# A sixth projection unit interleaved with the index-score matmuls in the input-projection phase

A Trainium2 kernel in raw Bass, reviewed for correctness before it was run.

## The reference

~~~python
import math
import jax, jax.numpy as jnp
from jax import lax
import numpy as np
D_MODEL = 1024
BATCH = 1
SEQ = 1024
DEPTH = 1
DEC_BATCH = 1
DEC_SEQ = 32
PAST_LEN = 1024
CHUNK = 64
Q_BLOCK = 128
HEAD_DIM = 64
FOX_HEADS = 8
DSA_HEADS = 8
DSA_KV_HEADS = 2
IDX_HEADS = 4
IDX_DIM = 64
IDX_TOPK_MAX = 256
ROPE_THETA = 500000.0
ROT_DIM = HEAD_DIM // 4
FOX_WIDTH = FOX_HEADS * HEAD_DIM
DSA_WIDTH = DSA_HEADS * HEAD_DIM
DSA_KV_WIDTH = DSA_KV_HEADS * HEAD_DIM
MIX_WIDTH = FOX_WIDTH + DSA_WIDTH
D_FF = -(-8 * D_MODEL // (3 * 256)) * 256
ALPHA = (2 * DEPTH) ** 0.25
BETA = (8 * DEPTH) ** -0.25
LN_EPS = 1e-5
FORGET_BIAS_INIT = 3.0
IN_SIZES = (FOX_WIDTH, FOX_WIDTH, FOX_WIDTH, FOX_HEADS,
            DSA_WIDTH, DSA_KV_WIDTH, DSA_KV_WIDTH, IDX_HEADS * IDX_DIM, IDX_DIM, IDX_HEADS)
IN_WIDTH = sum(IN_SIZES)
IN_VALUE_PARTS = (2, 6)
kernel_name = "fox_dsa_hybrid_stream_step"
def layer_norm(x, g, b):
    xf = x.astype(jnp.float32)
    mu = jnp.mean(xf, -1, keepdims=True)
    var = jnp.mean(jnp.square(xf - mu), -1, keepdims=True)
    return ((xf - mu) * lax.rsqrt(var + LN_EPS) * g + b).astype(x.dtype)
def rope_tables(positions):
    half = ROT_DIM // 2
    inv_freq = ROPE_THETA ** (-jnp.arange(half, dtype=jnp.float32) * 2.0 / ROT_DIM)
    ang = positions.astype(jnp.float32)[:, None] * inv_freq[None, :]
    return jnp.cos(ang), jnp.sin(ang)
def partial_rope(x, cos, sin):
    half = ROT_DIM // 2
    x1, x2 = x[..., :half], x[..., half:ROT_DIM]
    cos = cos.astype(x.dtype)
    sin = sin.astype(x.dtype)
    return jnp.concatenate([x1 * cos - x2 * sin, x2 * cos + x1 * sin, x[..., ROT_DIM:]], axis=-1)
def project_inputs(x, positions, w_in, b_forget):
    B, S, _ = x.shape
    points, acc = [], 0
    for size in IN_SIZES[:-1]:
        acc += size
        points.append(acc)
    fq, fk, fv, ff, dq, dk, dv, iq, ik, iw = jnp.split(x @ w_in, points, axis=-1)
    cos, sin = rope_tables(positions)
    c4, s4 = cos[None, :, None, :], sin[None, :, None, :]
    fox_q = fq.reshape(B, S, FOX_HEADS, HEAD_DIM)
    fox_k = fk.reshape(B, S, FOX_HEADS, HEAD_DIM)
    fox_v = fv.reshape(B, S, FOX_HEADS, HEAD_DIM)
    fox_logf = jax.nn.log_sigmoid((ff + b_forget).astype(jnp.float32))
    dsa_q = partial_rope(dq.reshape(B, S, DSA_HEADS, HEAD_DIM), c4, s4)
    dsa_k = partial_rope(dk.reshape(B, S, DSA_KV_HEADS, HEAD_DIM), c4, s4)
    dsa_v = dv.reshape(B, S, DSA_KV_HEADS, HEAD_DIM)
    idx_q = partial_rope(iq.reshape(B, S, IDX_HEADS, IDX_DIM), c4, s4)
    idx_k = partial_rope(ik, cos[None], sin[None])
    return fox_q, fox_k, fox_v, fox_logf, dsa_q, dsa_k, dsa_v, idx_q, idx_k, iw
def fox_prompt(q, k, v, logf):
    B, S, H, Dh = q.shape
    ct = jnp.cumsum(logf, axis=1).transpose(0, 2, 1)
    kpos = jnp.arange(S)
    scale = Dh ** -0.5
    def block(i):
        start = i * Q_BLOCK
        qb = lax.dynamic_slice_in_dim(q, start, Q_BLOCK, axis=1)
        cq = lax.dynamic_slice_in_dim(ct, start, Q_BLOCK, axis=2)
        s = jnp.einsum('bqhd,bshd->bhqs', qb, k).astype(jnp.float32) * scale
        s = s + cq[..., None] - ct[:, :, None, :]
        qpos = start + jnp.arange(Q_BLOCK)
        s = jnp.where(kpos[None, :] <= qpos[:, None], s, -jnp.inf)
        p = jax.nn.softmax(s, axis=-1).astype(v.dtype)
        return jnp.einsum('bhqs,bshd->bqhd', p, v)
    out = lax.map(block, jnp.arange(S // Q_BLOCK))
    return jnp.moveaxis(out, 0, 1).reshape(B, S, H * Dh)
def fox_sample(q, k_new, v_new, lf_new, k_past, v_past, lf_past):
    B, T, H, Dh = q.shape
    P = k_past.shape[1]
    k = jnp.concatenate([k_past, k_new], axis=1)
    v = jnp.concatenate([v_past, v_new], axis=1)
    lp = lf_past.astype(jnp.float32)
    d_past = lax.cumsum(lp, axis=1, reverse=True) - lp
    c_new = jnp.cumsum(lf_new.astype(jnp.float32), axis=1)
    key_bias = jnp.concatenate([d_past, -c_new], axis=1)
    s = jnp.einsum('bqhd,bshd->bhqs', q, k).astype(jnp.float32) * Dh ** -0.5
    s = s + c_new.transpose(0, 2, 1)[..., None] + key_bias.transpose(0, 2, 1)[:, :, None, :]
    kpos = jnp.arange(P + T)
    qpos = P + jnp.arange(T)
    s = jnp.where(kpos[None, :] <= qpos[:, None], s, -jnp.inf)
    p = jax.nn.softmax(s, axis=-1).astype(v.dtype)
    return jnp.einsum('bhqs,bshd->bqhd', p, v).reshape(B, T, H * Dh)
def gathered_attention(q, k, v, idx, valid):
    B, Q, H, Dh = q.shape
    KVH = k.shape[2]
    gather = jax.vmap(lambda t, i: t[i])
    ks = gather(k, idx)
    vs = gather(v, idx)
    qg = q.reshape(B, Q, KVH, H // KVH, Dh)
    s = jnp.einsum('bqhgd,bqnhd->bqhgn', qg, ks).astype(jnp.float32) * Dh ** -0.5
    s = jnp.where(valid[:, :, None, None, :], s, -jnp.inf)
    p = jax.nn.softmax(s, axis=-1).astype(v.dtype)
    return jnp.einsum('bqhgn,bqnhd->bqhgd', p, vs).reshape(B, Q, H * Dh)
def dsa_select_attend(q, iq, iw, q_pos, k, v, ik, k_pos, top_k):
    logits = jnp.einsum('bqhd,bsd->bqhs', iq, ik)
    score = jnp.einsum('bqh,bqhs->bqs', iw, jax.nn.relu(logits)).astype(jnp.float32)
    q_chunk = q_pos // CHUNK
    adm = (k_pos[None, :] // CHUNK) <= q_chunk[:, None]
    score = jnp.where(adm[None], score, -jnp.inf)
    _, idx = lax.top_k(score, top_k)
    valid = (k_pos[idx] // CHUNK) <= q_chunk[None, :, None]
    return gathered_attention(q, k, v, idx, valid)
def dsa_prompt(q, iq, iw, k, v, ik, top_k):
    B, S = q.shape[:2]
    kpos = jnp.arange(S)
    def block(i):
        start = i * Q_BLOCK
        sl = lambda t: lax.dynamic_slice_in_dim(t, start, Q_BLOCK, axis=1)
        return dsa_select_attend(sl(q), sl(iq), sl(iw), start + jnp.arange(Q_BLOCK), k, v, ik, kpos, top_k)
    out = lax.map(block, jnp.arange(S // Q_BLOCK))
    return jnp.moveaxis(out, 0, 1).reshape(B, S, -1)
def post_sublayers(x, mix, ln1_g, ln1_b, w_gate, w_up, w_down, ln2_g, ln2_b):
    h = layer_norm(ALPHA * x + mix, ln1_g, ln1_b)
    f = (jax.nn.silu(h @ w_gate) * (h @ w_up)) @ w_down
    return layer_norm(ALPHA * h + f, ln2_g, ln2_b)
def setup_inputs(seed: int = 0) -> dict:
    key = jax.random.key(seed)
    ks = jax.random.split(key, 20)
    f32 = jnp.float32
    n = lambda k, s: jax.random.normal(k, s, f32)
    x_prompt = n(ks[0], (BATCH, SEQ, D_MODEL))
    x_sample = n(ks[1], (DEC_BATCH, DEC_SEQ, D_MODEL))
    cache_fox_k = n(ks[2], (DEPTH, DEC_BATCH, PAST_LEN, FOX_HEADS, HEAD_DIM))
    cache_fox_v = n(ks[3], (DEPTH, DEC_BATCH, PAST_LEN, FOX_HEADS, HEAD_DIM)) * BETA
    cache_fox_logf = jax.nn.log_sigmoid(FORGET_BIAS_INIT + n(ks[4], (DEPTH, DEC_BATCH, PAST_LEN, FOX_HEADS)))
    cache_dsa_k = n(ks[5], (DEPTH, DEC_BATCH, PAST_LEN, DSA_KV_HEADS, HEAD_DIM))
    cache_dsa_v = n(ks[6], (DEPTH, DEC_BATCH, PAST_LEN, DSA_KV_HEADS, HEAD_DIM)) * BETA
    cache_idx_k = n(ks[7], (DEPTH, DEC_BATCH, PAST_LEN, IDX_DIM))
    col_scale = jnp.concatenate([jnp.full((sz,), BETA if i in IN_VALUE_PARTS else 1.0, f32)
                                 for i, sz in enumerate(IN_SIZES)])
    w_in = n(ks[8], (DEPTH, D_MODEL, IN_WIDTH)) * D_MODEL ** -0.5 * col_scale
    b_forget = FORGET_BIAS_INIT + 0.5 * n(ks[9], (DEPTH, FOX_HEADS))
    w_out = n(ks[10], (DEPTH, MIX_WIDTH, D_MODEL)) * MIX_WIDTH ** -0.5 * BETA
    ln1_g = 1.0 + 0.05 * n(ks[11], (DEPTH, D_MODEL))
    ln1_b = 0.02 * n(ks[12], (DEPTH, D_MODEL))
    w_gate = n(ks[13], (DEPTH, D_MODEL, D_FF)) * D_MODEL ** -0.5
    w_up = n(ks[14], (DEPTH, D_MODEL, D_FF)) * D_MODEL ** -0.5 * BETA
    w_down = n(ks[15], (DEPTH, D_FF, D_MODEL)) * D_FF ** -0.5 * BETA
    ln2_g = 1.0 + 0.05 * n(ks[16], (DEPTH, D_MODEL))
    ln2_b = 0.02 * n(ks[17], (DEPTH, D_MODEL))
    return {"x_prompt": x_prompt, "x_sample": x_sample,
            "cache_fox_k": cache_fox_k, "cache_fox_v": cache_fox_v, "cache_fox_logf": cache_fox_logf,
            "cache_dsa_k": cache_dsa_k, "cache_dsa_v": cache_dsa_v, "cache_idx_k": cache_idx_k,
            "w_in": w_in, "b_forget": b_forget, "w_out": w_out, "ln1_g": ln1_g, "ln1_b": ln1_b,
            "w_gate": w_gate, "w_up": w_up, "w_down": w_down, "ln2_g": ln2_g, "ln2_b": ln2_b}
def reference(x_prompt, x_sample, cache_fox_k, cache_fox_v, cache_fox_logf, cache_dsa_k, cache_dsa_v,
              cache_idx_k, w_in, b_forget, w_out, ln1_g, ln1_b, w_gate, w_up, w_down, ln2_g, ln2_b):
    S = x_prompt.shape[1]
    T = x_sample.shape[1]
    P = cache_fox_k.shape[2]
    topk_prompt = min(IDX_TOPK_MAX, S // 4)
    topk_sample = min(IDX_TOPK_MAX, (P + T) // 4)
    pos_p = jnp.arange(S)
    pos_s = P + jnp.arange(T)
    kpos_s = jnp.arange(P + T)
    yp, ys = x_prompt, x_sample
    p_st = [[] for _ in range(6)]
    s_st = [[] for _ in range(6)]
    for l in range(DEPTH):
        fq, fk, fv, flf, dq, dk, dv, iq, ik, iw = project_inputs(yp, pos_p, w_in[l], b_forget[l])
        fox_o = fox_prompt(fq, fk, fv, flf)
        dsa_o = dsa_prompt(dq, iq, iw, dk, dv, ik, topk_prompt)
        mix = jnp.concatenate([fox_o, dsa_o], axis=-1) @ w_out[l]
        yp = post_sublayers(yp, mix, ln1_g[l], ln1_b[l], w_gate[l], w_up[l], w_down[l], ln2_g[l], ln2_b[l])
        for lst, arr in zip(p_st, (fk, fv, flf, dk, dv, ik)):
            lst.append(arr)
        gq, gk, gv, glf, eq, ek, ev, jq, jk, jw = project_inputs(ys, pos_s, w_in[l], b_forget[l])
        fox_s = fox_sample(gq, gk, gv, glf, cache_fox_k[l], cache_fox_v[l], cache_fox_logf[l])
        k_all = jnp.concatenate([cache_dsa_k[l], ek], axis=1)
        v_all = jnp.concatenate([cache_dsa_v[l], ev], axis=1)
        ik_all = jnp.concatenate([cache_idx_k[l], jk], axis=1)
        dsa_s = dsa_select_attend(eq, jq, jw, pos_s, k_all, v_all, ik_all, kpos_s, topk_sample)
        mix_s = jnp.concatenate([fox_s, dsa_s], axis=-1) @ w_out[l]
        ys = post_sublayers(ys, mix_s, ln1_g[l], ln1_b[l], w_gate[l], w_up[l], w_down[l], ln2_g[l], ln2_b[l])
        for lst, arr in zip(s_st, (gk, gv, glf, ek, ev, jk)):
            lst.append(arr)
    p_fox_k, p_fox_v, p_fox_logf, p_dsa_k, p_dsa_v, p_idx_k = [jnp.stack(a, axis=0) for a in p_st]
    s_fox_k, s_fox_v, s_fox_logf, s_dsa_k, s_dsa_v, s_idx_k = [jnp.stack(a, axis=0) for a in s_st]
    return (yp, ys, p_fox_k, p_fox_v, p_fox_logf, p_dsa_k, p_dsa_v, p_idx_k,
            s_fox_k, s_fox_v, s_fox_logf, s_dsa_k, s_dsa_v, s_idx_k)
_drawn_inputs = setup_inputs
def setup_inputs(seed=0):
    import zlib
    import numpy as np
    out = dict(_drawn_inputs(seed))
    spreads = {}
    factors = {'cache_fox_k': 2.694,
     'cache_fox_logf': 8.0,
     'cache_dsa_k': 3.407,
     'cache_idx_k': 3.069,
     'ln1_b': 2.841,
     'ln2_b': 2.88}
    for name, (base, spread) in spreads.items():
        noise = np.random.default_rng([zlib.crc32(name.encode()), seed]).standard_normal(out[name].shape)
        drawn = base * np.exp(spread * noise) if base else spread * noise
        out[name] = __import__('jax').numpy.asarray(drawn.astype(out[name].dtype))
    for name, factor in factors.items():
        out[name] = (out[name] * factor).astype(out[name].dtype)
    return out
~~~

## The kernel before

This version passed the check below.

Parts that the change does not touch are left out, as marked.

~~~python
import concourse.bass as bass
from concourse import mybir
F32 = mybir.dt.float32
F32R = mybir.dt.float32r
BF16 = mybir.dt.bfloat16
FP16 = mybir.dt.float16
I32 = mybir.dt.int32
I8 = mybir.dt.int8
I16 = mybir.dt.int16
U16 = mybir.dt.uint16
ALU = mybir.AluOpType
ACT = mybir.ActivationFunctionType
P = 128
D = 1024
KD = D // P
SEQ, NEW, PAST = 1024, 32, 1024
ROWS = SEQ + NEW
NT = SEQ // P
TILES = [(t, t * P, P) for t in range(NT)] + [(NT, SEQ, NEW)]
KEYS_S = PAST + NEW
HD = 64
FOX_H, DSA_H, KV_H, IDX_H = 8, 8, 2, 4
ROT = HD // 4
HALF = ROT // 2
CHUNK = 64
TOPK = 256
D_FF = -(-8 * D // (3 * 256)) * 256
ALPHA = 2.0 ** 0.25
LN_EPS = 1e-5
SCALE = HD ** -0.5
BIG = 1e30
LOWEST = -3e38
C_FQ, C_FK, C_FV = 0, 512, 1024
C_FF = 1536
C_DQ = C_FF + FOX_H
C_DK = C_DQ + DSA_H * HD
C_DV = C_DK + KV_H * HD
C_IQ = C_DV + KV_H * HD
C_IK = C_IQ + IDX_H * HD
C_IW = C_IK + HD
IN_WIDTH = C_IW + IDX_H
TC = ROWS // 3
NCH = 3
SEG = []
# ... lines 45 to 49 left out
SCORES = _at + KEYS_S
NSEG = len(SEG)
ON_DVE = [(3, 2), (4, 0)]
ON_ACT = [(6,), (5, 1)]
COL = {j: i for i, j in enumerate(j for part in range(2) for j in ON_DVE[part] + ON_ACT[part])}
SETS = [slice(0, 3), slice(3, NSEG)]
ACT_COLS = [slice(2, 3), slice(5, 7)]
N_ACT = sum(len(x) for x in ON_ACT)
BITS = 16
# ... lines 59 to 71 left out
def build(nc, d):
# ... lines 73 to 100 left out
    c["scale_rows"] = nc.dram_tensor("scale_rows", (2 * NT * KV_H, BH * P), F32, kind="Internal").ap()
    c["loaded"] = [nc.alloc_semaphore(f"loaded{i}") for i in range(NT + 1)]
    c["loaded_at"] = [0] * (NT + 1)
    d["down_a"] = nc.dram_tensor("down_a", (7, NB, P, 4 * P), F32, kind="Internal").ap()
    d["down_w"] = nc.dram_tensor("down_w", (4, NB, P, 4 * P), F32, kind="Internal").ap()
    d["kept"] = nc.dram_tensor("kept_rows", (4, P, D), F32, kind="Internal").ap()
    for name in ("stacked_even", "stacked_odd", "kb_loaded0", "c_done", "bias_stored", "lf_loaded"):
        c[name] = nc.alloc_semaphore("fox_" + name)
    project(nc, d, c)
    c["loaded_at"] = [x + 48 * (k < KD) for k, x in enumerate(c["loaded_at"])]
    for name in ("dsa_k_loaded", "wo_hi_done", "wo_lo_done", "mT_hi_done", "mT_lo_done"):
        c[name] = nc.alloc_semaphore(name)
    fox(nc, d, c)
    dsa(nc, d, c)
    c["loaded_at"] = [x + (48, 48, 48, 32, 32, 16, 16, 16, 16)[i] for i, x in enumerate(c["loaded_at"])]
    mix_and_ffn(nc, d, c)
IX = (IDX_H + 1) * HD
GROUPS = [("ix", [(C_IQ, IX + IDX_H), (C_FF, FOX_H)], False),
          ("dq", [(C_DQ, 256)], False), ("fv", [(C_FV, 256)], False),
          ("dq", [(C_DQ + 256, 256)], False), ("fv", [(C_FV + 256, 256)], False),
          ("dkv", [(C_DK, 256)], False),
          ("fk", [(C_FK, 256)], True), ("fk", [(C_FK + 256, 256)], True),
          ("fq", [(C_FQ, 256)], True), ("fq", [(C_FQ + 256, 256)], True)]
NG = len(GROUPS)
FK = [g[0] for g in GROUPS].index("fk")
FILLS = 5
IX_GAP = 3
TOGETHER = 4
X_PARTS = [slice(0, TOGETHER * P), slice(TOGETHER * P, ROWS)]
def width(g):
    return sum(n for _, n in GROUPS[g][1])
UNITS = []
for _g, (_name, _, _tr) in enumerate(GROUPS):
    if _tr:
        UNITS += [(_g, _m, _c) for _m in range(2) for _c in range(NCH)]
    else:
        UNITS += [(_g, _t, None) for _t in range(NT + 1)]
OF_GROUP = [[u for u, x in enumerate(UNITS) if x[0] == g] for g in range(NG)]
ROPED = [u for u, x in enumerate(UNITS) if GROUPS[x[0]][0] in ("ix", "dq", "dkv")]
STAGED = [u for u, x in enumerate(UNITS) if GROUPS[x[0]][0] != "ix"]
TRANS = [u for u, x in enumerate(UNITS) if GROUPS[x[0]][2]]
NSTAGE = 4
def stack_even(sp, c, c_, to):
    lower, upper, cols = slice(0, HD), slice(HD, P), slice(0, SEQ)
    q, k_hi, k_lo = to
    sp.dma_start(f32(q[lower, cols]), f32(c["qT_hi"][lower, c_, cols])).then_inc(c["stacked_even"], 16)
    sp.dma_start(f32(q[upper, cols]), f32(c["qT_lo"][lower, c_, cols])).then_inc(c["stacked_even"], 16)
    for part in (lower, upper):
        sp.dma_start(f32(k_hi[part, cols]), f32(c["kT_hi"][lower, c_, cols])).then_inc(c["stacked_even"], 16)
        sp.dma_start(f32(k_lo[part, cols]), f32(c["kT_lo"][lower, c_, cols])).then_inc(c["stacked_even"], 16)
def stack_odd(sp, c, c_):
    lower, upper, cols = slice(0, HD), slice(HD, P), slice(0, SEQ)
    for to, of in (("qT_hi", "qT_lo"), ("kT_hi", "kT_hi"), ("kT_lo", "kT_lo")):
        sp.dma_start(f32(c[to][lower, c_, cols]), f32(c[of][upper, c_, cols])).then_inc(c["stacked_odd"], 16)
def project(nc, d, c):
    from contextlib import ExitStack
    with ExitStack() as ctx:
        def sem(name):
            return ctx.enter_context(nc.semaphore(name))
        tr, rest, end = c["t_region"], c["rest"], c["end"]
        pl = Places(nc, rest, end)
        x_hi = pl("x_hi", [P, KD, ROWS], F32R)
        x_lo = pl("x_lo", [P, KD, ROWS], F32R)
        first = Places(nc, pl.at, pl.at + 4 * KD * 256)
        w_hi = [pl(f"w_hi{s}", [P, KD, 256], F32R) for s in range(2)]
        second = Places(nc, pl.at, pl.at + 4 * KD * 256)
        w_lo = [pl(f"w_lo{s}", [P, KD, 256], F32R) for s in range(2)]
        third = Places(nc, pl.at, pl.at + 4 * KD * 256)
        w_raw = pl("w_raw", [P, KD, 256], F32)
        c["stack0"] = [first("stack0_q", [P, SEQ], F32R), first("stack0_k_hi", [P, SEQ], F32R),
                       second("stack0_k_lo", [P, SEQ], F32R)]
        ones = Places(nc, second.at, second.end)("ones", [FOX_H, SEQ], F32)
        c["key_bias0"] = second("key_bias0", [P, SEQ], F32)
        negc = third("negc", [FOX_H, SEQ], F32)
        lf_past = c["lf_past"] = third("lf_past", [FOX_H, PAST], F32)
        half = tr + (rest - tr) // 2
        a = Places(nc, tr, half)
        x_raw = a("x_raw", [P, KD, ROWS], F32)
        a = Places(nc, tr, half)
        ix_row = a("ix_row", [P, NT + 1, IX + HD], F32)
        relu = [a(f"relu{s}", [P, KEYS_S], F32) for s in range(2)]
        past_ik = a("past_ik", [P, PAST], F32)
        b = Places(nc, half, rest)
        iT_hi = b("iT_hi", [P, 3, ROWS], F32R)
        iT_lo = b("iT_lo", [P, 3, ROWS], F32R)
        iT_new = b("iT_new", [P, 3, NEW], F32)
        above_buf = Places(nc, half, rest)("above_top", [P, KEYS_S], F32)
        b = Places(nc, half, rest)
        w0_raw = b("w0_raw", [P, KD, width(0)], F32)
        w0_hi = b("w0_hi", [P, KD, width(0)], F32R)
        w0_lo = b("w0_lo", [P, KD, width(0)], F32R)
        stage = [pl(f"stage{s}", [P, TC], F32) for s in range(NSTAGE)]
        iwff = pl("iwff", [P, NT + 1, IDX_H + FOX_H], F32)
        zf = pl("zf", [P, NT + 1, FOX_H], F32)
        az = pl("az", [P, NT + 1, FOX_H], F32)
        lz = pl("lz", [P, NT + 1, FOX_H], F32)
        bf = pl("b_forget_rows", [P, FOX_H], F32)
        cos = pl("cos", [P, NT + 1, HALF], F32)
        sin = pl("sin", [P, NT + 1, HALF], F32)
        ra = pl("rope_a", [P, IDX_H + 1, HALF], F32)
        rb = pl("rope_b", [P, IDX_H + 1, HALF], F32)
        rc = pl("rope_c", [P, IDX_H + 1, HALF], F32)
        rd = pl("rope_d", [P, IDX_H + 1, HALF], F32)
        key_buf = pl("key_buf", [P, KEYS_S], I32)
        cnt = pl("cnt", [P, NSEG], F32)
        want = pl("want", [P, NSEG], F32)
        reached = pl("reached", [P, NSEG], F32)
        candidate = pl("candidate", [P, NSEG], F32)
        low = pl("low", [P, NSEG], F32)
        sides = pl("sides", [P, NSEG], F32)
        most = pl("most", [P, NSEG], F32)
        konst = pl("konst", [P, NSEG], F32)
        top_value = pl("top_value", [P, NSEG], F32)
        top_key = pl("top_key", [P, NSEG], F32)
        bias_new = pl("bias_new", [FOX_H, NEW], F32)
        score, ident = c["score"], c["ident"]
        pj = ctx.enter_context(nc.psum_tensor("pj", [P, 2, 512], F32))
        pi = ctx.enter_context(nc.psum_tensor("pi", [P, 6 * 512], F32))
        allowed, lowered, offset = (pi[:, c0:c0 + NSEG] for c0 in (1024, 1032, 1040))
        x_loaded, loaded_at = c["loaded"], c["loaded_at"]
        x_hi_done, x_lo_done = sem("x_hi_done"), sem("x_lo_done")
        w0_loaded, w_loaded, w_hi_done, w_lo_done = sem("w0_loaded"), sem("w_loaded"), sem("w_hi_done"), sem("w_lo_done")
        unit_done, unit_out = sem("unit_done"), sem("unit_out")
        roped = sem("roped")
        t_lo_done = sem("t_lo_done")
        stage_free = [sem(f"stage_free{s}") for s in range(NSTAGE)]
        small_loaded, past_loaded = sem("small_loaded"), sem("past_loaded")
        consts, rope_step = sem("consts"), sem("rope_step")
        i_tr, i_hi, i_lo, i_new = sem("i_tr"), sem("i_hi"), sem("i_lo"), sem("i_new")
        i_qk, i_relu, i_sum = sem("i_qk"), sem("i_relu"), sem("i_sum")
        z_done, l_done, logf_done = sem("z_done"), sem("l_done"), sem("logf_done")
        step = sem("step")
        key_done, planes_done = sem("key_done"), sem("planes_done")
        aim = [sem("aim_x"), sem("aim_y")]
        act_counted, top_set, above_done = sem("act_counted"), sem("top_set"), sem("above_done")
        rest_done, low_set, side_done = sem("rest_done"), sem("low_set"), sem("side_done")
        bank_step = sem("rows_out")
        ranked, lfT_done = sem("ranked"), sem("lfT_done")
        c_done, bias_stored = c["c_done"], c["bias_stored"]
        block = ctx.enter_context(nc.Block())
        x_rows = d["xT"].rearrange("(k p) n -> k p n", p=P)
        w_cols = d["w_in"].rearrange("(k p) n -> p k n", p=P)
        def weights(g):
            return (w0_raw, w0_hi, w0_lo) if g == 0 else (w_raw, w_hi[g % 2], w_lo[g % 2])
        def hi_plane(j):
            _, at, rows, L = SEG[j]
            return score[0:rows, at:at + L].bitcast(I16)[:, 0:L]
        def lo_plane(j):
            _, at, rows, L = SEG[j]
            return score[0:rows, at:at + L].bitcast(U16)[:, L:2 * L]
        def key(j):
            _, at, rows, L = SEG[j]
            return score[0:rows, at:at + L]
        def above(j):
            buf = key_buf[:, :].bitcast(F32) if MASKED.index(j) % 2 else above_buf[:, :]
            return buf[0:SEG[j][2], 0:SEG[j][3]]
        def side(j):
            _, at, rows, L = SEG[j]
            return score[0:rows, at:at + L].bitcast(BF16)[:, 0:L]
        def flags(i, j):
            at = i * KEYS_S
            return key_buf[0:SEG[j][2], :].bitcast(BF16)[:, at:at + SEG[j][3]]
        def ranks(j):
            if j % 2 and j > 1 or j == NSEG - 1:
                return w_raw[0:SEG[j][2], :, :].rearrange("p k n -> p (k n)")[:, 0:SEG[j][3]]
            at = 512 if j == 1 else 0
            return pi[0:SEG[j][2], at:at + SEG[j][3]]
        def junk(j):
            rows, L = SEG[j][2:]
            if j == NSEG - 1:
                return key_buf[0:rows, :].bitcast(I8)[:, 3072:3072 + L]
            return pi[0:rows, 0:L]
        def marks(i, j):
            at = i * 896
            return key_buf[0:SEG[j][2], :].bitcast(BF16)[:, at:at + SEG[j][3]]
        def bank_number(u):
            if u < AFTER[0]:
                return u if u < 2 * TOGETHER else u % 2
            return (0, 2, 3, 4, 1)[(u - AFTER[0]) % 5]
        def bank(u, rows, n):
            b = bank_number(u)
            at = 512 * ((b + 1) % 6)
            return pj[0:rows, b, 0:n] if b < 2 else pi[0:rows, at:at + n]
        def before_in_bank(u):
            return max((v for v in range(u) if bank_number(v) == bank_number(u)), default=None)
        def loads_of(g):
            return 16 * sum(len(GROUPS[i][1]) for i in range(1, g + 1))
        def stage_value(i):
            return sum({"dkv": 32, "fq": 0}.get(GROUPS[UNITS[STAGED[j]][0]][0], 16)
                       for j in range(i % NSTAGE, i + 1, NSTAGE))
        def aims(p, r):
            return p * (BITS + 1) + r + 1
        def counts_by(p, r, part):
            return (p * BITS + r) * N_ACT + (len(ON_ACT[0]) if part == 0 else N_ACT)
        MASKED = ON_ACT[0] + ON_ACT[1] + ON_DVE[0] + ON_DVE[1]
        def ready_in_slot(u):
            k = u - AFTER[0]
            rows = sum(not GROUPS[UNITS[v][0]][2] for v in AFTER)
            return (4 * min(k, rows) + 5 * max(0, k - rows) + 4) // 3
        def chunks(j):
            L = SEG[j][3]
            if j == NSEG - 1:
                return [(0, 512), (512, PAST), (PAST, KEYS_S)]
            n = -(-L // 512)
            return [(i * L // n, (i + 1) * L // n) for i in range(n)]
        IDX = [(j, k, pair) for j in range(NSEG) for k in chunks(j) for pair in range(IDX_H // 2)]
        def index_bank(n, half):
            return pi[:, 1024 * (n % 3) + 512 * half:1024 * (n % 3) + 512 * half + 512]
        last = OF_GROUP[1][IX_GAP]
        BEFORE, BETWEEN = range(last), last
        FILLERS = range(last + 1, last + 1 + FILLS)
        def summed(n):
            j, (k0, k1), pair = IDX[n]
            return 2 * (k1 - k0) + 256 + (2 * SEG[j][3] if k1 == SEG[j][3] and pair == 1 else 0)
        TOTAL = sum(summed(n) for n in range(len(IDX)))
        UP_TO = [0] + [FILLS * KD * sum(summed(m) for m in range(n + 1)) // TOTAL for n in range(len(IDX))]
        def pieces(n):
            return [(FILLERS[x // KD], x % KD) for x in range(UP_TO[n], UP_TO[n + 1])]
        AFTER = range(FILLERS[-1] + 1, len(UNITS))
        @block.sync
        def _(sp):
            def load_w(g):
                if g >= 2:
                    sp.wait_ge(w_hi_done, g)
                    sp.wait_ge(w_lo_done, g)
                at = 0
                for c0, n in GROUPS[g][1]:
                    sp.dma_start(weights(g)[0][:, :, at:at + n], w_cols[:, :, c0:c0 + n])\
                        .then_inc(w_loaded, 16)
                    at += n
            (c0, n0), (c1, n1) = GROUPS[0][1]
            sp.dma_start(w0_raw[:, :, n0:n0 + n1], w_cols[:, :, c1:c1 + n1]).then_inc(w0_loaded, 16)
            for k in range(KD):
                sp.dma_start(w0_raw[:, k, 0:n0], w_cols[:, k, c0:c0 + n0]).then_inc(x_loaded[k], 16)
                sp.dma_start(x_raw[:, k, X_PARTS[0]], x_rows[k][:, X_PARTS[0]]).then_inc(x_loaded[k], 16)
            for k in range(KD):
                sp.wait_ge(x_hi_done, k + 1)
                sp.dma_start(x_raw[:, k, X_PARTS[1]], x_rows[k][:, X_PARTS[1]]).then_inc(x_loaded[k], 16)
            sp.dma_start(cos[:, :, :], d["cos"]).then_inc(small_loaded, 16)
            sp.dma_start(sin[:, :, :], d["sin"]).then_inc(small_loaded, 16)
            sp.dma_start(bf[:, :], d["b_forget"].partition_broadcast(P)).then_inc(small_loaded, 16)
            load_w(1)
            sp.wait_ge(x_lo_done, 2 * KD)
            for r in range(2):
                sp.dma_start(past_ik[r * HD:(r + 1) * HD, :], d["past_ikT"]).then_inc(past_loaded, 16)
            n_out = 0
            for g in range(NG):
                name = GROUPS[g][0]
                if g < 2:
                    load_w(g + 2)
                for u in OF_GROUP[g]:
                    _, t, ch = UNITS[u]
                    if u == OF_GROUP[g][3] and 2 <= g < NG - 2:
                        load_w(g + 2)
                    if GROUPS[g][2]:
                        s = STAGED.index(u) % NSTAGE
                        if name == "fk":
                            sp.wait_ge(unit_out, u + 1)
                            f0 = (g - FK) * 256 + t * P
                            sp.dma_start(d["fkT"][f0:f0 + P, ch * TC:(ch + 1) * TC],
                                         stage[s][:, :]).then_inc(stage_free[s], 16)
                        continue
                    _, r0, rows = TILES[t]
                    if u in ROPED:
                        sp.wait_ge(roped, ROPED.index(u) + 1)
                    else:
                        sp.wait_ge(unit_out, u + 1)
                    if name == "ix":
                        sp.dma_start(d["ik"][r0:r0 + rows, :], ix_row[0:rows, t, IX - HD:IX]).then_inc(bank_step, 16)
                        n_out += 16
                    if u not in STAGED:
                        continue
                    i = STAGED.index(u)
                    s = stage[i % NSTAGE]
                    if name == "dkv":
                        sp.dma_start(d["dk"][r0:r0 + rows, :], s[0:rows, 0:P]).then_inc(stage_free[i % NSTAGE], 16)
                        sp.dma_start(d["dv"][r0:r0 + rows, :], s[0:rows, P:2 * P]).then_inc(stage_free[i % NSTAGE], 16)
                    else:
                        c0 = GROUPS[g][1][0][0] - (C_DQ if name == "dq" else C_FV)
                        sp.dma_start(d[name][r0:r0 + rows, c0:c0 + 256], s[0:rows, 0:256])\
                            .then_inc(stage_free[i % NSTAGE], 16)
                if g == NG - 2:
                    sp.wait_ge(t_lo_done, TRANS.index(OF_GROUP[g][-1]) + 1)
                    stack_even(sp, c, 0, c["stack0"])
                if g == 2:
                    sp.wait_ge(logf_done, 1)
                    sp.dma_start(d["logf"][0:SEQ, :].rearrange("(t p) h -> p t h", p=P),
                                 c["logf"][:, 0:NT, :]).then_inc(bank_step, 16)
                    sp.dma_start(d["logf"][SEQ:ROWS, :], c["logf"][0:NEW, NT, :]).then_inc(bank_step, 16)
                    n_out += 32
            sp.wait_ge(c["stacked_even"], 96)
            stack_odd(sp, c, 0)
            sp.wait_ge(ranked, 2)
            sp.dma_start(lf_past[:, :], d["past_logfT"]).then_inc(c["lf_loaded"], 16)
            sp.wait_ge(c_done, 1)
            sp.dma_start(d["negc"], negc[:, :]).then_inc(bias_stored, 16)
            sp.wait_ge(c_done, 2)
            sp.dma_start(d["bias_s"][:, PAST:KEYS_S], bias_new[:, :]).then_inc(bias_stored, 16)
            sp.wait_ge(bias_stored, 32)
            sp.dma_start(c["key_bias0"][:, :], d["negc"][0].partition_broadcast(P)).then_inc(c["kb_loaded0"], 16)
            sp.wait_ge(bank_step, n_out)
            for s in range(NSTAGE):
                last = max(i for i in range(len(STAGED)) if i % NSTAGE == s)
                sp.wait_ge(stage_free[s], stage_value(last))
        @block.scalar
        def _(act):
            def split_w(g):
                n = width(g)
                act.wait_ge(w_loaded, loads_of(g))
                if g >= 3:
                    act.wait_ge(unit_done, OF_GROUP[g - 2][-1] + 1)
                raw, hi, _ = weights(g)
                nc.scalar.copy(hi[:, :, 0:n], raw[:, :, 0:n]).then_inc(w_hi_done, 1)
            def copy_out(u):
                g, t, ch = UNITS[u]
                name = GROUPS[g][0]
                act.wait_ge(unit_done, u + 1)
                if u in STAGED:
                    i = STAGED.index(u)
                    if i >= NSTAGE:
                        act.wait_ge(stage_free[i % NSTAGE], stage_value(i - NSTAGE))
                        if STAGED[i - NSTAGE] in TRANS:
                            act.wait_ge(t_lo_done, TRANS.index(STAGED[i - NSTAGE]) + 1)
                if GROUPS[g][2]:
                    if u == TRANS[0]:
                        act.wait_ge(i_sum, 2 * len(IDX))
                    hi = c["kT_hi"] if name == "fk" else c["qT_hi"]
                    m = 2 * ((g - FK) % 2) + t
                    sc = 1.0 if name == "fk" else SCALE
                    nc.scalar.activation(stage[i % NSTAGE][:, :], bank(u, P, TC), ACT.Copy, scale=sc)
                    nc.scalar.activation(hi[:, m, ch * TC:(ch + 1) * TC], bank(u, P, TC), ACT.Copy,
                                         scale=sc).then_inc(unit_out, 1)
                    return
                rows = TILES[t][2]
                if name == "ix":
                    if t == 0:
                        act.wait_ge(consts, 5)
                    nc.scalar.copy(iwff[0:rows, t, :], bank(u, rows, IX + IDX_H + FOX_H)[:, IX:])
                    dst, n = ix_row[0:rows, t, 0:IX], IX
                else:
                    dst, n = stage[i % NSTAGE][0:rows, 0:256], 256
                nc.scalar.copy(dst, bank(u, rows, n)).then_inc(unit_out, 1)
            def index_hi():
                for t, r0, rows in TILES:
                    act.wait_ge(i_tr, t + 1)
                    src = pi[:, (t % 6) * 512:(t % 6) * 512 + 3 * P].rearrange("p (a r) -> p a r", a=3)
                    nc.scalar.copy(iT_hi[:, :, r0:r0 + rows], src[:, :, 0:rows]).then_inc(i_hi, 1)
            def planes(j):
                rows, L = SEG[j][2:]
                act.wait_ge(key_done, j + 1)
                halves = key_buf[0:rows, 0:L]
                nc.scalar.copy(hi_plane(j), halves.bitcast(I16)[:, 1:2 * L:2])
                nc.scalar.copy(lo_plane(j), halves.bitcast(U16)[:, 0:2 * L:2]).then_inc(planes_done, 1)
            def index_relu():
                act.wait_ge(z_done, 1)
                nc.scalar.activation(az[:, :, :], az[:, :, :], ACT.Exp, scale=-1.0).then_inc(l_done, 1)
                act.wait_ge(l_done, 1)
                nc.scalar.activation(lz[:, :, :], az[:, :, :], ACT.Ln, bias=1.0).then_inc(l_done, 1)
                for n, (j, (k0, k1), pair) in enumerate(IDX):
                    rows, w = SEG[j][2], k1 - k0
                    act.wait_ge(i_qk, n + 1)
                    if n >= 2:
                        act.wait_ge(i_sum, 2 * (n - 1))
                    both = pi[0:rows, 1024 * (n % 3):1024 * (n % 3) + 1024].rearrange("p (h n) -> p h n", h=2)
                    nc.scalar.activation(relu[n % 2][0:rows, 0:2 * w].rearrange("p (h n) -> p h n", h=2), both[:, :, 0:w],
                                         ACT.Relu).then_inc(i_relu, 1)
                    for u, k in pieces(n):
                        if k == KD - 1:
                            take(u)
                    if k0 == 0 and pair == 1 and j >= 1:
                        planes(j - 1)
                planes(NSEG - 1)
            act.wait_ge(step, 1)
            nc.scalar.copy(most[:, 0:1], want[:, 0:1])
            act.wait_ge(w0_loaded, 16)
            for k in range(KD):
                act.wait_ge(x_loaded[k], loaded_at[k] + 32)
                last = nc.scalar.copy(w0_hi[:, k, :], w0_raw[:, k, :])
                if k == KD - 1:
                    last.then_inc(w_hi_done, 1)
                nc.scalar.copy(x_hi[:, k, X_PARTS[0]], x_raw[:, k, X_PARTS[0]]).then_inc(x_hi_done, 1)
            for k in range(KD):
                act.wait_ge(x_loaded[k], loaded_at[k] + 48)
                nc.scalar.copy(x_hi[:, k, X_PARTS[1]], x_raw[:, k, X_PARTS[1]]).then_inc(x_hi_done, 1)
            split_w(1)
            act.wait_ge(x_lo_done, 2 * KD)
            def take(u):
                g = UNITS[u][0]
                if u == OF_GROUP[g][0] and 1 <= g < NG - 1:
                    split_w(g + 1)
                copy_out(u)
            for u in BEFORE:
                take(u)
            index_hi()
            take(BETWEEN)
            index_relu()
            left, counts = list(AFTER), [0]
            def evacuate(k):
                while left and ready_in_slot(left[0]) <= k:
                    take(left.pop(0))
            def count(plane, j, bias, into):
                i = counts[0]
                if i >= 1:
                    act.wait_ge(act_counted, i)
                rows, col = SEG[j][2], slice(COL[j], COL[j] + 1)
                nc.scalar.activation(junk(j), plane(j), ACT.Sign, scale=-1.0, bias=bias[0:rows, col],
                                     accum_out=into[0:rows, col]).then_inc(act_counted, 1)
                counts[0] += 1
            act.wait_ge(i_relu, len(IDX))
            act.wait_ge(planes_done, NSEG)
            for p, plane in enumerate((hi_plane, key)):
                for r in range(BITS):
                    for part in range(2):
                        act.wait_ge(aim[part], aims(p, r))
                        for j in ON_ACT[part]:
                            if p == 1 and r == 0:
# ... lines 517 to 612 left out
        def _(pe):
            def unit(u, ks=range(KD)):
# ... lines 615 to 617 left out
                if ks[0] == 0:
# ... lines 619 to 622 left out
                    if bank_number(u) >= 2 and u >= AFTER[0]:
                        pe.wait_ge(i_relu, len(IDX))
                for k in ks:
                    if u in (0, TOGETHER):
# ... lines 627 to 652 left out
            def index_scores():
# ... lines 654 to 656 left out
                halves = [slice(HD * r, HD * r + HD) for r in range(2)]
                for n, (j, (k0, k1), q) in enumerate(IDX):
                    t, w = SEG[j][0], k1 - k0
                    if n >= 3:
# ... lines 661 to 695 left out
        def _(dve):
# ... lines 697 to 740 left out
            nc.vector.scalar_tensor_tensor(c["logf"][:, :, :], zf[:, :, :], 0.0, lz[:, :, :], ALU.min,
                                           ALU.subtract).then_inc(logf_done, 1)
            for i, (j, (k0, k1), pair) in enumerate(IDX):
                t, at, rows, L = SEG[j]
                w = k1 - k0
# ... lines 746 to 882 left out
BH = 4
LAG = 3
TR_BANKS = 3
SPLITS = 4
# ... lines 887 to 889 left out
class Batch:
    def __init__(self, b, items, group):
# ... lines 892 to 894 left out
        for i, it in enumerate(items):
            it.batch, it.i = self, i
            it.at = sum(o.keys for o in items[:i])
        blocks = [(k, min(P, self.keys - k)) for k in range(0, self.keys, P)]
        self.parts = [blocks[i:i + 4] for i in range(0, len(blocks), 4)] if self.sample else [[k] for k in blocks]
# ... lines 900 to 908 left out
class Step:
    def __init__(self, k, parts):
# ... lines 911 to 917 left out
        for batch, part in parts:
            self.pieces.append(Piece(batch, part, sum(len(x.items) for x in self.pieces)))
        self.cols = slice(0, sum(len(x.items) for x in self.pieces) * P)
    def firsts(self):
        return [x.batch for x in self.pieces if x.batch.first is self]
# ... lines 923 to 969 left out
FOX_AHEAD = [(1, 2, 0), (2, 1, 0), (1, 0, 1), (2, 0, 2), (1, 3, 2), (2, 3, 3), (1, 1, 4), (2, 2, 5)]
# ... lines 971 to 986 left out
DSA_AHEAD = [
# ... lines 988 to 1001 left out
def attention(nc, ctx, pl, exps, scales, c, tag, batches, parts_of_steps, ahead, source, loads, pe_first, act_first, dve_first, logits, bias,
              sample_values, sample_cols, places, out_sample, sp_beside=None, act_beside=None, pool_beside=None,
              dve_beside=None, pe_between=None, act_between=None, dve_between=None, spread=False, idle=(0, 0, 0)):
    def sem(name):
        return ctx.enter_context(nc.semaphore(f"{tag}_{name}"))
# ... lines 1007 to 1023 left out
    ps = ctx.enter_context(nc.psum_tensor(f"{tag}_logits", [P, 3 * 512], F32))
    pt = ctx.enter_context(nc.psum_tensor(f"{tag}_transposed", [P, TR_BANKS, 512], F32))
    po = ctx.enter_context(nc.psum_tensor(f"{tag}_outputs", [P, 2, 512], F32))
# ... lines 1027 to 1151 left out
    def _(act):
# ... lines 1153 to 1157 left out
        def hi(x):
            s, bank = x.k % SPLITS, pt[:, x.k % TR_BANKS, :]
            act.wait_ge(tr_done, x.k + 1)
            if x.sample:
                full, rest = sum(kn == P for _, kn in x.blocks) * P, x.blocks[-1][1]
                if full:
                    last = nc.scalar.copy(eT[s][:, 0:full], bank[:, 0:full])
# ... lines 1165 to 1283 left out
def fox(nc, d, c):
    from contextlib import ExitStack
    with ExitStack() as ctx:
        def sem(name):
            return ctx.enter_context(nc.semaphore(name))
# ... lines 1289 to 1325 left out
        S = c
# ... lines 1327 to 1476 left out
MIX_ORDER = [1, 5, 2, 6, 3, 7, 0, 4, NT]
W_RAW = 5
W_LOADS = {-2: (0, 1, 2), -1: (3, 4), 0: (5, 6, 7)}
M_FIRST = 0
Q_ORDER = [7, 3, 6, 2, 5, NT, 1, 4, 0]
Q_GROUPS = [(1, 2), (3, 4, 5), (6, 7), (8,)]
W_ACT = {-1: (0, 1, 2), 3: (3, 4), 4: (5, 6), 6: (7,)}
W_DVE = {(-1, 0): (0,), (0, 0): (1,), (0, 1): (2,), (3, 1): (3, 4), (4, 1): (5, 6), (6, 1): (7,)}
# ... lines 1485 to 1494 left out
def dsa(nc, d, c):
    from contextlib import ExitStack
    with ExitStack() as ctx:
        def sem(name):
            return ctx.enter_context(nc.semaphore(name))
# ... lines 1500 to 1529 left out
        S = c
# ... lines 1531 to 1811 left out
SAMPLE_AT = 4
# ... lines 1813 to 1961 left out
NB = D_FF // (2 * P)
NF = D_FF // P
PART = ROWS // 2
PIECE = PART // 2
KH = KD // 2
SLOTS = 9
RAWS = 4
LATE = 8
SAMPLES_FROM = 4
S_OUT = 2 * NB + 3
S_SCALE = S_OUT + 5
TILE_ORDER = [1, 2, 3, 0]
SCHEME = [("A11", "B11", "X"), ("S2", "T2", "Y"), ("A12", "B21", "X"), ("S1", "T1", "Z"), ("S3", "T3", "Y"),
          ("A22", "T4", "V"), ("S4", "B22", "Z")]
NQ = len(SCHEME)
Q_OF = {a: q for q, (a, _, _) in enumerate(SCHEME)}
DOWN = [("A11", "B11", 0), ("A12", "B21", 0), ("S2", "T2", 4), ("S1", "T1", 0), ("S4", "B22", 0), ("S3", "T3", 4), ("A22", "T4", 0)]
A_AT = {"A11": 0, "A12": 1, "A22": 2, "S1": 3, "S2": 4, "S3": 5, "S4": 6}
W_AT = {"T1": 0, "T3": 1, "T4": 2, "T2": 3}
OPENS = [True, False, True, True, False, False, True]
TILE_BY_TILE = [4, 0, 0, 3, 0, 0, LATE]
ADDED = [[(0, 1), (4, 0), (4, 1)], [(0, 0)], [(0, 1)], [(4, 1)], [(0, 1)], [(4, 0), (4, 1)], [(4, 0)]]
STEPS = 7 * NB
def wide(s):
    return s < 2 * NB
def uses_up_to(s):
    return s + 1 - sum(1 for p in range(2, 7) if p * NB + NB - 1 < s)
def added_at(p, i, k):
    return sum(4 * len(ADDED[x]) for x in range(p)) + i * len(ADDED[p]) + k + 1
def added_before(p, cell):
    return max((x for x in range(p) if cell in ADDED[x]), default=None)
# ... lines 1993 to 1996 left out
S_HIGHS = {"first": ["B12", "B22 kept", "B11", "B21"], "T1": ["T1"], "T2": ["T2"], "rest": ["T3", "T4", "B22"]}
EARLY = [("S", "first"), ("B11", 0), ("B11", 1), ("B11", 2), ("B21", 0)]
PAIRED = [(x, j) for x, j0 in (("T3", 0), ("B22", 0), ("T3", 2), ("B22", 2), ("T4", 0), ("T4", 2)) for j in (j0, j0 + 1)]
TRANSPOSED = EARLY + [("B21", 1), ("B21", 2), ("T1", 0), ("T1", 1), ("T1", 2), ("T2", 0), ("B11", 3), ("T1", 3), ("T2", 1),
                      ("B21", 3), ("T2", 2), ("T2", 3)] + PAIRED
COPIED = EARLY + [("B21", 1), ("B21", 2), ("T1", 0), ("T1", 1), ("T1", 2), ("T2", 0), ("S", "T1"), ("B11", 3), ("T1", 3),
                  ("S", "T2"), ("T2", 1), ("B21", 3), ("T2", 2), ("T2", 3), ("S", "rest")] + PAIRED
LOWERED = EARLY + [("T1", 0), ("T1", 1), ("B21", 1), ("B11", 3), ("T1", 2), ("S", "T1"), ("T2", 0), ("B21", 2), ("T1", 3), ("B21", 3),
                   ("S", "T2"), ("T2", 1), ("T2", 2), ("T2", 3)] + PAIRED[:6] + [("S", "rest")] + PAIRED[6:]
BANKS = {("B11", 0): 2, ("B11", 1): 3, ("B11", 2): 4, ("B21", 0): 5, ("B21", 1): 3, ("B21", 2): 4, ("T1", 0): 2, ("T1", 1): 5,
         ("T1", 2): 6, ("T2", 0): 7, ("B11", 3): 0, ("T1", 3): 2, ("T2", 1): 6, ("B21", 3): 3, ("T2", 2): 7, ("T2", 3): 6}
BANKS.update({(x, j): 7 - j % 2 for x in ("T3", "B22", "T4") for j in range(4)})
ROWS_MADE = [("T1", 0), ("T1", 1), ("T1", 2), ("T2", 0), ("T2", 1), ("T1", 3), ("T2", 2), ("T2", 3)] + [
# ... lines 2010 to 2026 left out
def mix_and_ffn(nc, d, c):
    from contextlib import ExitStack
    with ExitStack() as ctx:
        def sem(name):
            return ctx.enter_context(nc.semaphore(name))
        pp = ctx.enter_context(nc.psum_tensor("ffn", [P, 8, 512], F32))
# ... lines 2033 to 2110 left out
        NM = 2 * NB
        NP = NM * NQ
# ... lines 2113 to 2138 left out
        LN_ROUND = [list(range(0, 4)), list(range(4, 8))]
# ... lines 2140 to 2826 left out
_OUTS = {"y": (ROWS, D), "fkT": (FOX_H * HD, ROWS), "fv": (ROWS, FOX_H * HD), "logf": (ROWS, FOX_H),
         "dk": (ROWS, KV_H * HD), "dv": (ROWS, KV_H * HD), "ik": (ROWS, HD)}
_SCRATCH = {"dq": (ROWS, DSA_H * HD), "negc": (FOX_H, SEQ), "bias_s": (FOX_H, KEYS_S)}
def kernel(**inputs):
# ... lines 2831 to 2850 left out
    d = {k: nc.dram_tensor("in_" + k, v.shape, mybir.dt.from_np(v.dtype), kind="ExternalInput").ap()
         for k, v in arrays.items()}
    for k, shape in _OUTS.items():
        d[k] = nc.dram_tensor("out_" + k, shape, F32, kind="ExternalOutput").ap()
    for k, shape in _SCRATCH.items():
        d[k] = nc.dram_tensor("scratch_" + k, shape, F32, kind="Internal").ap()
# ... lines 2857 to 2867 left out
~~~

## The change

While the indexer's scores are computed, TensorE fills its waiting time with pieces of projection units. The change adds one more unit to these fillers, the first row tile of the first `fv` group. The existing five units keep their pacing up to the last two index steps, and the sixth unit's eight K-slices are placed in those two steps. TensorE should then have less projection work left when the top-k search begins.

~~~diff
--- before.py
+++ after.py
@@ -307,14 +307,15 @@
         def index_bank(n, half):
             return pi[:, 1024 * (n % 3) + 512 * half:1024 * (n % 3) + 512 * half + 512]
         last = OF_GROUP[1][IX_GAP]
         BEFORE, BETWEEN = range(last), last
-        FILLERS = range(last + 1, last + 1 + FILLS)
+        FILLERS = range(last + 1, last + 2 + FILLS)
         def summed(n):
             j, (k0, k1), pair = IDX[n]
             return 2 * (k1 - k0) + 256 + (2 * SEG[j][3] if k1 == SEG[j][3] and pair == 1 else 0)
         TOTAL = sum(summed(n) for n in range(len(IDX)))
-        UP_TO = [0] + [FILLS * KD * sum(summed(m) for m in range(n + 1)) // TOTAL for n in range(len(IDX))]
+        UP_TO = [0] + [FILLS * KD * sum(summed(m) for m in range(n + 1)) // TOTAL for n in range(len(IDX) - 2)]
+        UP_TO += [(FILLS + 1) * KD - 2, (FILLS + 1) * KD]
         def pieces(n):
             return [(FILLERS[x // KD], x % KD) for x in range(UP_TO[n], UP_TO[n + 1])]
         AFTER = range(FILLERS[-1] + 1, len(UNITS))
         @block.sync
~~~

## The check

The check is the build for the chip, then a run in the instruction-level simulator with its race detector on. The run must end, and the outputs must be finite and agree with the reference within bounds. The ways it can end:

A. it passes
B. a data race: two accesses to the same memory (SBUF, PSUM or DRAM) that nothing orders, a PSUM bank conflict among them
C. a semaphore race: a wait that different increments can meet, or an increment or clear that is not ordered with a wait and can change what the wait sees
D. deadlock or hang: instructions wait on each other for ever, whether the build finds the cycle, the simulator stops, or the run times out
E. NaN or inf turns up in an output or on the way
F. wrong values: finite, but they differ from the reference by more than the check allows
G. a read of memory that was never written or still holds another tile's data, or an access out of bounds
H. the build refuses the kernel: no space, an operand or instruction that the hardware rules do not allow, or a check of the builder such as low-precision accumulation
I. the chip stops the program with an error

## The review, before the run

**Unit arithmetic.** Groups 0 to 5 hold nine units each, so group 1 is units 9..17. `last` is 12 and `BEFORE` is 0..11. `FILLERS` grows from 13..17 to 13..18, and `AFTER` now starts at 19. Unit 18 is the first filler outside group 1. It is an `fv` unit, staged but not roped.

**Pieces.** The visible tables imply seven segments. With lengths 384, 512, 640, 768, 896, 1024 and 1056, `IDX` has 26 entries and `TOTAL` is 38336.
- The kept comprehension ends at n=23 with 40*35584//38336 = 37. Then come 46 and 48.
- Step n=24 gets x=37..45, which is unit 17 k=5..7 and unit 18 k=0..5. Step n=25 gets unit 18 k=6,7.
- The list is monotone, covers all 48 slices once, and `FILLERS[5]` exists.
- A step that spans two units is not new: the old n=11 took x=14..16.

**PSUM.** Unit 18 is below `AFTER[0]`, so its bank is 18 % 2 = 0, in `pj`. The index products use `pi`.
- Its predecessor in the bank is unit 16, which ACT takes at n=20, well before TensorE needs the bank at n=24.
- Unit 19 also gets bank 0, from `(0, 2, 3, 4, 1)[0]`. `before_in_bank(19)` is 18, so two consecutive units share a bank. That costs a stall but is ordered, because the lookup is computed from the bank numbers.
- Unit 20 is the first of `AFTER` in `pi`. The `pe.wait_ge(i_relu, len(IDX))` rule keys on `AFTER[0]` and moves with it.

**Weights for unit 18.** TensorE now needs group 2's high and low parts before the last index product. If the low split came after the index sums, this would be a cycle.
- SP rules that out. `load_w(3)` waits for `w_hi_done` and `w_lo_done` at 3, and SP issues it before any group 1 output.
- The old filler unit 13 already needed unit 9's output through `stage_free[0]`, inside `index_relu`. So both splits of group 2 already had to finish by about n=5.

**ACT in the last step.** `take(18)` first runs `split_w(3)`.
- It waits for `loads_of(3)` = 48, whose load was issued early as above.
- It waits for `unit_done` at 18, which TensorE reaches at n=24. That also protects `w_hi[1]`, last read by group 1.
- `copy_out(18)` then waits for `unit_done` at 19. The relu of n=25 is already issued, and TensorE needs nothing later from ACT to finish unit 18.

**Stage buffers.** Unit 18 is staged index 9, slot 1, and waits for `stage_value(5)` = 32, meaning unit 14 has been roped and stored. This is the least trusted place, because the rope code is not shown. A cycle needs that rope to sit behind `planes_done` of the last segment, which ACT now signals after `take(18)`. The `summed` estimate contains no rope work, and unit 13's rope already had to complete inside the same loop. Unit 14 is evacuated around n=11, so an in-order rope engine should reach it in time.

**Counters.** Units are still taken in order 0..77, so `unit_out`, `unit_done`, `stage_free` and the `ROPED` indices keep their values. SP treats unit 18 as before, waiting for `unit_out` at 19.

**Later slots.** `ready_in_slot` now has rows=35. The first unit stays in slot 1, and `ready_in_slot` gives 86 for the last. `AFTER` banks rotate by one unit. Unseen code after the units could assume a particular final bank, but the allocation is parameterised by `FILLS` and `IX_GAP`.

**Numerics and shapes.** Unit 18 is a full 128-row tile, 256 columns wide, with the same K order. Index and projection accumulation groups stay in different banks, so their start flags do not interfere. As the Trainium skill's "PSUM — Partial Sum Buffer" states, a group's first matmul clears the written bits of its own bank only.

A 0.86, B 0.03, C 0.01, D 0.06, E 0.005, F 0.015, G 0.01, H 0.01, I 0.00

Forecast: A

## The result

The version passed the check.

## An earlier try

An earlier version of this change failed with a data race:

~~~text
RaceCondition: Single-core race (core 0)
WRITE(w_hi1_65) without proper synchronization with prior op READ(w_hi1_65) which is PE instruction #609, but this WRITE is only synchronized with PE instructions through #604.
Prior Instruction I-2238 :  PE Matmult out=[dt.float32@pj_set+512:[[1024, 32], [1, 256]]] in=[dt.float32r@w_hi1_65_set+1280:[[2048, 128], [1, 256]], dt.float32r@x_lo_63_set+6304:[[8448, 128], [1, 32]]] start_tensor_calc=False stop_tensor_calc=False tile_size=(128, 32) tile_position=(0, 0) 
Current Instruction I-563 : ACT TensorCopy wait:S[unit_done]>=18 out=[dt.float32r@w_hi1_65_set:[[2048, 128], [1, 2048]]] in=[dt.float32@w_raw_68_set:[[2048, 128], [1, 2048]]]  update:S[w_hi_done]++1
~~~

From that version to this one:

~~~diff
--- before.py
+++ after.py
@@ -307,22 +307,22 @@
         def index_bank(n, half):
             return pi[:, 1024 * (n % 3) + 512 * half:1024 * (n % 3) + 512 * half + 512]
         last = OF_GROUP[1][IX_GAP]
         BEFORE, BETWEEN = range(last), last
         FILLERS = range(last + 1, last + 2 + FILLS)
         def summed(n):
             j, (k0, k1), pair = IDX[n]
             return 2 * (k1 - k0) + 256 + (2 * SEG[j][3] if k1 == SEG[j][3] and pair == 1 else 0)
         TOTAL = sum(summed(n) for n in range(len(IDX)))
-        UP_TO = [0] + [FILLS * KD * sum(summed(m) for m in range(n + 1)) // TOTAL for n in range(len(IDX))]
+        UP_TO = [0] + [FILLS * KD * sum(summed(m) for m in range(n + 1)) // TOTAL for n in range(len(IDX) - 2)]
+        UP_TO += [(FILLS + 1) * KD - 2, (FILLS + 1) * KD]
         def pieces(n):
-            spread = [(FILLERS[x // KD], x % KD) for x in range(UP_TO[n], UP_TO[n + 1])]
-            return spread + [(FILLERS[-1], k) for k in range(KD) if n == len(IDX) - 2]
+            return [(FILLERS[x // KD], x % KD) for x in range(UP_TO[n], UP_TO[n + 1])]
         AFTER = range(FILLERS[-1] + 1, len(UNITS))
         @block.sync
         def _(sp):
             def load_w(g):
                 if g >= 2:
                     sp.wait_ge(w_hi_done, g)
                     sp.wait_ge(w_lo_done, g)
                 at = 0
                 for c0, n in GROUPS[g][1]:
~~~

## Which parts matter

Each of these was run through the same check:

- the change without its part at lines 311 to 311 (from `FILLERS = range(last + 1, last + 1 + FILLS)`) of the kernel before: was refused by the build ("IndexError: range object index out of range /   line 406, in project: @block.scalar /   line 497, in _: index_relu()")
- the change without its part at lines 316 to 316 (from `UP_TO = [0] + [FILLS * KD * sum(summed(m) for m in range(n + 1)) // TO`) of the kernel before: deadlocked ("DeadlockException: Deadlock detected! / simulate(): machine quiescent with 48 timeline(s) still parked — deadlock: /   core 0 I-1312: parked on SemWait { wait: SyncWait { sync_type: semaphore, id: 119, ant_name: Some("w_hi_done"), wait_mode: sem_ge_imm, wait_value: Some(4), wait_reg: None }, receive_overhead_ns: 35 }")

## Why

The risky place is a counting semaphore that stands for a particular unit. `split_w(3)` overwrites `w_hi[1]`, because `weights(g)` uses `w_hi[g % 2]` and groups 1 and 3 share that buffer. Its guard is `act.wait_ge(unit_done, OF_GROUP[g - 2][-1] + 1)`, which for g=3 is 18. The value 18 means "units 0 to 17 are finished" only if those eighteen units are the first eighteen that TensorE finishes.

**The passing order.** With the segment lengths the review inferred (the lines that build `SEG` are left out), `UP_TO[24]` = 37, then 46 and 48.
- Step n=24 takes slots 37..45: unit 17 k=5,6,7, then unit 18 k=0..5.
- Step n=25 takes slots 46 and 47: unit 18 k=6,7.

One increasing slot list serves both units, so unit 17's last slice comes before unit 18's first, and `unit_done` = 18 is unit 17's increment. On ACT, `if k == KD - 1: take(u)` gives `take(17)` at n=24 and `take(18)` at n=25, in the same order.

**The earlier try.** It kept the old pacing and appended all eight slices of unit 18 at `n == len(IDX) - 2`. The old formula stays at 37 through n=24 and reaches 40 only at n=25. Unit 18 therefore ran at n=24, and unit 17 k=5,6,7 at n=25. Unit 18's completion was then the eighteenth increment and satisfied a wait meant for unit 17.

The race report fits this.
- Its ACT copy carries `wait:S[unit_done]>=18` and writes `w_hi1_65`.
- The unordered reader has weight offset 1280 = 5*256, which is k=5.
- Its `x_lo` offset 6304 = 5*1056 + 1024 is the 32-row tile, and its output `pj_set+512` is bank 1. That is unit 17, k=5.

**`FILLERS` and `UP_TO` must change together.** With the old five-unit `FILLERS`, slot 40 asks for `FILLERS[5]`, and the build stops with the IndexError in `index_relu()`.

With the long `FILLERS` and the old `UP_TO`, `AFTER` starts at unit 19 and no slot names unit 18. In the code shown, `take(18)` is the only call that runs `split_w(3)`, the fourth increment of `w_hi_done`. In code order on SP, `load_w(4)` waits for `w_hi_done` >= 4 before it issues its load. On ACT, the next increment in the code shown is `split_w(4)` in `take(27)`, and it first waits for that load. The message names a wait for 4 among 48 parked instructions. It does not say which engine that wait is on, nor which wait stopped first.

**Buffers.** Unit 18 uses `pj` bank 0, and `before_in_bank` makes unit 16 its predecessor there and unit 18 the predecessor of unit 19. The passing run shows no race. The TensorE wait that uses this lookup is in lines left out.

**Not settled.** The TensorE code that issues the pieces and increments `unit_done` is left out, as is the low split of group 3. Unit order on TensorE is read from `pieces` and agrees with the race report. Whether the 46/48 split matters, as against placing all of unit 18 after unit 17 in n=24, was not run. Nothing shown says whether the change saves time.

## On a chip

The pass does not show whether the extra filler shortens the run on a chip; nothing shown measures it. The Trainium skill's "PSUM — Partial Sum Buffer" says that an increment on a trailing nop is not a completion signal, and that the increment belongs on the producing engine instruction or on a drain; the line that increments `unit_done` is left out, so that point rests on the simulator's race detector alone.

## The review in hindsight

The forecast was right. The deciding step was the slot count: "Step n=24 gets x=37..45, which is unit 17 k=5..7 and unit 18 k=0..5", together with "It waits for `unit_done` at 18, which TensorE reaches at n=24. That also protects `w_hi[1]`, last read by group 1."

One step is thin. The review did not say that the wait for 18 protects `w_hi[1]` only because unit 17 finishes before unit 18. "Units are still taken in order 0..77" speaks of ACT's copies and of counter values, not of this dependence.

It also named the stage buffers as the place that deserves least trust. The earlier try shows that the reuse of `w_hi[1]` behind a counted wait was a delicate place too: the same extra unit, with its slices placed before unit 17's last three, is a race.

## What to carry to other kernels

When work items are reordered or interleaved, list every wait that uses a running count to stand for one particular item, and check that the producer still finishes items in the order the count assumes. Here the wait for `unit_done` at 18 was unchanged between the racing and the passing version; what differed was which steps hold the slices of units 17 and 18, and with that the order of the two units. When a range of items is lengthened, check that the schedule that walks it is lengthened too: here the longer schedule alone gave an index error, and the longer range alone a deadlock, where the missing item also carried the next weight split.
